# A change to a kernel

A Trainium2 kernel in raw Bass. Each change is traced through the code before it is run; then its result is given, and at the end why.

## The inputs

From the reference program:

~~~python
D_MODEL = 1024
BATCH = 1
SEQ = 512
DEPTH = 1
CTX_LEN = 256
GRID_W = 64
GLA_HEADS = 4
GLA_DK = 128
GLA_DV = 256
GLA_RANK = 16
GLA_TAU = 16.0
GLA_CHUNK = 64
GLA_QK = GLA_HEADS * GLA_DK
GLA_V = GLA_HEADS * GLA_DV
RET_HEADS = 4
RET_DK = 128
RET_DV = 256
RET_CHUNK = 128
RET_QK = RET_HEADS * RET_DK
RET_V = RET_HEADS * RET_DV
ROPE_BASE = 10000.0
N_GROUPS = 4
EXPERTS_PER_GROUP = 8
N_EXPERTS = N_GROUPS * EXPERTS_PER_GROUP
TOP_K = 2
EXPERT_FF = 256
MOE_BLOCK = 128
NORM_EPS = 1e-6
IN_SPLITS = (GLA_QK, GLA_QK, GLA_V, GLA_V, GLA_RANK, GLA_RANK,
             RET_QK, RET_QK, RET_V, RET_V, D_MODEL, D_MODEL)
IN_WIDTH = sum(IN_SPLITS)
PLE_DIM = 256
ROPE_THETA = 500000.0
EPS = 1e-6
NEG_INF = -1e30
MIX_WIDTH = D_MODEL
MLA_V_DIM = 64
MLA_NOPE_DIM = 64
MLA_ROPE_DIM = 32
MLA_QK_DIM = MLA_NOPE_DIM + MLA_ROPE_DIM
MLA_WIDTH = MIX_WIDTH // 2
MLA_HEADS = MLA_WIDTH // MLA_V_DIM
MLA_Q_RANK = 3 * D_MODEL // 8
MLA_KV_RANK = 4 * MLA_V_DIM
Q_BLOCK = 128
def setup_inputs(seed=0):
    out = dict(first_inputs(seed))
    for name, value in second_inputs(seed + 1).items():
        if name != "x":
            out[name + "_2"] = value
    return out
def setup_inputs(seed=0):
    import zlib
    import numpy as np
    out = dict(_drawn_inputs(seed))
    spreads = {}
    factors = {}
    for name, (base, spread) in spreads.items():
        noise = np.random.default_rng([zlib.crc32(name.encode()), seed]).standard_normal(out[name].shape)
        drawn = base * np.exp(spread * noise) if base else spread * noise
        out[name] = __import__('jax').numpy.asarray(drawn.astype(out[name].dtype))
    for name, factor in factors.items():
        out[name] = (out[name] * factor).astype(out[name].dtype)
    return out
~~~

## The kernel

This version passes the check below. Parts that the changes do not touch are left out, as marked.

~~~python
from contextlib import ExitStack
import itertools
import numpy as np
import concourse.bass as bass
from concourse import mybir
F32 = mybir.dt.float32
U32 = mybir.dt.uint32
I32 = mybir.dt.int32
ALU = mybir.AluOpType
ACT = mybir.ActivationFunctionType
AX = mybir.AxisListType
P = 128
D = 1024
KD = D // P
S = 512
# ... lines 16 to 18 left out
TOK = S + CT
NCH = TOK // P
WBLK = 512
H1 = 4
DK = 128
DV = 256
# ... lines 25 to 34 left out
class Env:
# ... lines 36 to 42 left out
        self.used = 0
# ... lines 44 to 46 left out
    def sb(self, name, shape, dt=F32):
        return self.ctx.enter_context(self.nc.sbuf_tensor(name, shape, dt))
    def sem(self, name):
        return self.ctx.enter_context(self.nc.semaphore(name))
    def again(self, name, n):
        if name not in self.shared:
            self.shared[name] = [self.sem(name), 0]
        sem, base = self.shared[name]
# ... lines 55 to 72 left out
def product_done(env, eng, t):
    eng.wait_ge(env.bank_full[t[0]], t[1] + 1)
def evacuated(env, eng, t):
    eng.wait_ge(env.bank_free[t[0]], t[1] + 1)
def load_blocks(env, sp, ahead=2, until=None):
    nc = env.nc
    ahead = 0 if env.hold else ahead
# ... lines 80 to 83 left out
        env.issued = b + 1
# ... lines 85 to 89 left out
        self.env, self.sem = env, env.again("dve_chain", 0)[0]
# ... lines 91 to 96 left out
        self.env, self.sem = env, env.again("dve_chain", 0)[0]
    def __call__(self, eng, steps, then=None):
        for ins in steps:
# ... lines 100 to 106 left out
def col(env, name, j=0, n=1):
# ... lines 108 to 120 left out
def stage_modulation(env, rows):
# ... lines 122 to 124 left out
    with ExitStack() as st:
        w = st.enter_context(nc.sbuf_tensor("ada_w", [P, ADA_FIRST, KD * WBLK], F32))
        row = st.enter_context(nc.sbuf_tensor("ada_row", [P, ADA_FIRST * WBLK], F32))
# ... lines 128 to 131 left out
        with nc.Block() as block:
# ... lines 133 to 157 left out
            def _(v):
# ... lines 159 to 164 left out
                nc.vector.tensor_tensor(
                    env.ada[:, 0:16, :], env.ps[:, t_col[0], 0:32].rearrange("p (j c) -> p j c", c=2),
                    col(env, "b_ada", 0, 16).unsqueeze(2).broadcast_to([P, 16, 2]), ALU.add).then_inc(
                    env.bank_free[t_col[0]], 1)
                evacuated(env, v, t_col)
                for n in range(2):
                    nc.vector.scalar_tensor_tensor(env.gain[:, n, :], env.ada[:, 8:16, n], 1.0,
                                                   col(env, "norm_mix", 0, 8), ALU.add, ALU.mult).then_inc(cols_done, 1)
# ... lines 173 to 187 left out
class LateModulation:
    def __init__(self, env, st, name):
        self.env, nc = env, env.nc
        self.w = st.enter_context(nc.sbuf_tensor(name + "_w", [P, 3, KD * WBLK], F32))
        self.row = st.enter_context(nc.sbuf_tensor(name + "_row", [P, ADA_LATER * WBLK], F32))
# ... lines 193 to 197 left out
        self.diag_set, self.col_set = env.sem(name + "_diag_set"), env.sem(name + "_col_set")
        self.tiles = []
    def load(self, sp, first, last):
        env, nc = self.env, self.env.nc
        if first == 0:
            nc.sync.dma_start(self.brow[:].rearrange("p g d -> p (g d)"),
                              env.dram["b_gates"].broadcast_to([P, 2 * D])).then_inc(self.b_in, 16)
# ... lines 205 to 212 left out
        env, t = self.env, self.tiles[n]
# ... lines 214 to 216 left out
        env, nc = self.env, self.env.nc
# ... lines 218 to 222 left out
    def columns_on_vector(self, v, t_bc):
        env, nc = self.env, self.env.nc
        v.wait_ge(self.b_in, self.b0 + 16)
        v.wait_ge(env.const_in, 48)
        wide = [P, 4, P]
        for n, t in enumerate(t_bc):
            product_done(env, v, t)
            if n // 2 in (0, 3):
                gate, cs = n // 6, slice(n % 2 * WBLK, (n % 2 + 1) * WBLK)
                nc.vector.tensor_tensor(env.gates[:, gate, cs], env.ps[:, t[0], :], self.brow[:, gate, cs],
                                        ALU.add).then_inc(env.bank_free[t[0]], 1)
# ... lines 234 to 238 left out
            nc.vector.tensor_tensor(spread, env.ps[:, t[0], :].rearrange("p (j q) -> p j q", q=P),
                                    env.ident[:].unsqueeze(1).broadcast_to(wide), ALU.mult).then_inc(env.bank_free[t[0]], 1)
# ... lines 241 to 243 left out
        nc.vector.tensor_tensor(env.ada[:, 24:40, 0], env.ada[:, 24:40, 0], col(env, "b_ada", 24, 16),
                                ALU.add).then_inc(self.diag_set, 1)
        v.wait_ge(self.diag_set, 1)
        nc.vector.scalar_tensor_tensor(env.gain[:, 2, :], env.ada[:, 32:40, 0], 1.0,
                                       col(env, "norm_ffn", 0, 8), ALU.add, ALU.mult).then_inc(self.cols_done, 1)
        v.wait_ge(self.cols_done, self.cols0 + 1)
class NormRows:
    def __init__(self, env, st, name, src, nt, xn):
        self.env, self.src, self.nt, self.xn = env, src, nt, xn
# ... lines 253 to 258 left out
    def on_scalar(self, act):
# ... lines 260 to 264 left out
        nc.scalar.activation(self.rs[:], self.ss[:], ACT.Sqrt, scale=1.0 / D, bias=self.env.eps[:, 0:1]).then_inc(self.rms_done, 1)
        act.wait_ge(self.inv_done, self.r0 + 1)
        for t in range(1, self.nt, 2):
            nc.scalar.activation(self.xn[:, t, :], self.src(t), ACT.Copy, scale=self.ss[:, t:t + 1]).then_inc(self.done, 1)
# ... lines 269 to 276 left out
class TileNorm:
    def __init__(self, env, st, name, gain, shift=None, rows=None, row=None):
        self.env, self.gain, self.shift = env, gain, shift
# ... lines 280 to 284 left out
            self.rows = [xn[:, t, :] for t in range(NT)]
        self.sq_done, self.sq0 = env.again("norm_sq", NT)
        self.rms_done, self.r0 = env.again("norm_rms", NT)
# ... lines 288 to 293 stand in the diff
        nc = self.env.nc
        nc.scalar.activation(self.rows[t], self.env.h[:, t, :], ACT.Square, accum_out=self.ss[:, t, :]).then_inc(self.sq_done, 1)
        act.wait_ge(self.sq_done, self.sq0 + t + 1)
        nc.scalar.activation(self.rs[:, t, :], self.ss[:, t, :], ACT.Sqrt, scale=1.0 / D,
                             bias=self.env.eps[:, 0:1]).then_inc(self.rms_done, 1)
    def rows_on_vector(self, v, t):
# ... lines 300 to 303 left out
        if self.row is not None and t < GT:
# ... lines 305 to 309 left out
        env, nc = self.env, self.env.nc
        pe.wait_ge(self.done, self.done0 + t + 1)
        for half, tl in enumerate(self.tiles[t]):
# ... lines 313 to 315 left out
                                         self.rows[t][:, (4 * half + j) * P:(4 * half + j + 1) * P], env.ident[:])
            mm.then_inc(env.bank_full[tl[0]], 1)
    def columns_on_scalar(self, act, t):
# ... lines 319 to 325 stand in the diff
                ins = nc.scalar.activation(out, got, ACT.Copy, scale=self.gain(j))
            else:
                ins = nc.scalar.activation(out, got, ACT.Identity, scale=self.gain(j), bias=self.shift(j))
        ins.then_inc(env.bank_free[tl[0]], 1)
    def columns_on_vector(self, v, t):
# ... lines 331 to 337 stand in the diff
                ins = nc.vector.tensor_scalar(out, got, self.gain(j), None, ALU.mult)
            else:
                ins = nc.vector.tensor_scalar(out, got, self.gain(j), self.shift(j), ALU.mult, ALU.add)
        ins.then_inc(env.bank_free[tl[0]], 1)
    def columns_ready(self, eng, t):
        for tl in self.tiles[t]:
            evacuated(self.env, eng, tl)
def stage_norm(env, name, src, parts, dst, store=None, made=None):
    nc = env.nc
    nt = sum(p[1] for p in parts)
    work = [(p, j, env.tile()) for p in parts for j in range(KD)]
    with ExitStack() as st:
# ... lines 350 to 352 left out
        with nc.Block() as block:
# ... lines 354 to 362 left out
            def _(act):
                if made is None:
                    rows.on_scalar(act)
                for (t0, n, gain, shift), j, t in work[1::2]:
                    product_done(env, act, t)
                    out, got = dst[:, j, t0 * P:(t0 + n) * P], env.ps[:, t[0], 0:n * P]
                    if shift is None:
                        ins = nc.scalar.activation(out, got, ACT.Copy, scale=gain(j))
                    else:
                        ins = nc.scalar.activation(out, got, ACT.Identity, scale=gain(j), bias=shift(j))
                    ins.then_inc(env.bank_free[t[0]], 1)
            @block.vector
            def _(v):
                if made is None:
                    rows.on_vector(v)
                for (t0, n, gain, shift), j, t in work[0::2]:
                    product_done(env, v, t)
                    out, got = dst[:, j, t0 * P:(t0 + n) * P], env.ps[:, t[0], 0:n * P]
                    if shift is None:
                        ins = nc.vector.tensor_scalar(out, got, gain(j), None, ALU.mult)
                    else:
                        ins = nc.vector.tensor_scalar(out, got, gain(j), shift(j), ALU.mult, ALU.add)
                    ins.then_inc(env.bank_free[t[0]], 1)
# ... lines 386 to 395 left out
def project(env, pe, t, out, w, lo, hi, rhs):
    bank_ready(env, pe, t)
    for k in range(KD):
        mm = env.nc.tensor.matmul(out, w[:, k, lo:hi], rhs(k), start=(k == 0), stop=(k == KD - 1))
    mm.then_inc(env.bank_full[t[0]], 1)
def chunks(ap):
    return ap.rearrange("p (c t) -> p c t", t=P)
def stage_gla_project(env, B):
    nc, dram = env.nc, env.dram
    hT = env.hT
# ... lines 406 to 412 left out
    for half in range(2):
        v_t.append([(t, env.tile()) for t in range(NCH)])
        b_v.append(env.take_block(v_t[half][-1][1]))
    lr_in, keep_set, e_done, ln_done, g_done, c_done = (
        env.sem(n) for n in ("lr_in", "keep_set", "gate_exp", "gate_ln", "gate_log", "gate_sum"))
    with ExitStack() as st:
# ... lines 419 to 421 left out
        gate = st.enter_context(nc.sbuf_tensor("gate_log", [P, 2 * H1, TOK], F32))
        ea = B.sum
        keep = st.enter_context(nc.sbuf_tensor("keep", [P, TOK], F32))
        with nc.Block() as block:
# ... lines 426 to 431 left out
            def _(act):
                for j, t in enumerate(q_t):
                    product_done(env, act, t)
                    nc.scalar.activation(B.q[:, j, :], env.ps[:, t[0], :], ACT.Copy, scale=DK ** -0.5).then_inc(
# ... lines 436 to 440 left out
                for n, (i, lo, w, t) in enumerate(z_t):
                    evacuated(env, act, t)
                    nc.scalar.activation(ea[:, i, lo:lo + w], ea[:, i, lo:lo + w], ACT.Exp, scale=-1.0).then_inc(e_done, 1)
# ... lines 444 to 446 left out
                for half in range(2):
                    for i, t in v_t[half]:
                        product_done(env, act, t)
                        nc.scalar.activation(B.v[:, i, half * WBLK:(half + 1) * WBLK], env.ps[:, t[0], :],
                                             ACT.Copy).then_inc(env.bank_free[t[0]], 1)
# ... lines 452 to 518 left out
    for hd in range(H1):
# ... lines 520 to 744 left out
def stage_branch(env, name, oT, yT, first, late=None):
    nc, hT = env.nc, env.hT
# ... lines 747 to 835 left out
def stage_ret_project(env, R):
    nc, hT, dram = env.nc, env.hT, env.dram
# ... lines 838 to 844 left out
    for half in range(2):
# ... lines 846 to 900 left out
def by_token(env, pe, t, n, w, i, lo=0):
# ... lines 902 to 906 left out
def stage_ret_core(env, R, oT):
# ... lines 908 to 917 left out
    with ExitStack() as stk:
# ... lines 919 to 928 left out
        with nc.Block() as block:
# ... lines 930 to 1002 left out
            def _(pe):
# ... lines 1004 to 1012 left out
                for hd in range(H1):
# ... lines 1014 to 1021 left out
                    for I, t in enumerate(ov):
                        bank_ready(env, pe, t)
                        out, ts = env.ps[:, t[0], 0:DV], slice(I * P, (I + 1) * P)
# ... lines 1025 to 1042 left out
        N = TileNorm(env, st, name, gain, shift)
        tl = [env.tiles(2)]
# ... lines 1045 to 1097 left out
def stage_rownorm(env, name, dst, row_name, store=None, stored=None):
# ... lines 1099 to 1105 left out
    with ExitStack() as st:
        row = st.enter_context(nc.sbuf_tensor(name + "_row", [P, D], F32))
        sq = st.enter_context(nc.sbuf_tensor(name + "_sqs", [P, 2, D], F32))
# ... lines 1109 to 1142 left out
NE = NG * EPG
# ... lines 1144 to 1148 left out
PICKS = 2
EB = P // 2
LATER = (PICKS * S - PICKS) // EB + 1
NEB = NE + LATER
NB = NEB // 2
# ... lines 1154 to 1157 left out
ROUND = 6
UNUSED = 8192.0
GUW = KD * 2 * EF
def stage_router(env, E):
# ... lines 1162 to 1164 left out
    with ExitStack() as st:
# ... lines 1166 to 1168 left out
        before, row_no, block_no = T("before", [P, P]), T("row_no", [P, ROWB]), T("block_no", [P, NB])
# ... lines 1170 to 1177 left out
        starts, at = T("starts", [P, NE]), T("at", [P, NT, NE])
# ... lines 1179 to 1182 left out
        used, order_e = T("used", [P, LATER]), T("order_e", [P, NEB])
        jump, beyond = T("jump", [P, NE]), T("beyond", [P, NT, NE])
        with nc.Block() as block:
# ... lines 1186 to 1234 left out
            def _(v):
                step = Group(env)
                V = nc.vector
                ts = range(NT)
# ... lines 1239 to 1324 left out
def stage_experts(env, E):
# ... lines 1326 to 1333 left out
    with ExitStack() as st:
        T = lambda n, s, d=F32: st.enter_context(nc.sbuf_tensor("ex_" + n, s, d))
        idx, to = T("idx", [P, SLOT], U32), T("to", [P, SLOT], U32)
        spare = env.hT[:].rearrange("p k t -> p (k t)")
# ... lines 1338 to 1345 left out
        with nc.Block() as block:
# ... lines 1347 to 1380 left out
            def _(sp):
                def expert(at):
                    return nc.sync.value_load(E.block_expert[0:1, bass.ds(at, 1)], min_val=0, max_val=NE - 1)
                def load(i, n, slots, lo, hi, got):
                    for h in range(2):
# ... lines 1386 to 1388 left out
                        if n % 3 and h == n % 3 % 2:
                            used = nc.sync.value_load(E.later_used[0:1, bass.ds(4 * i + 2 * (n // 3) + h, 1)],
# ... lines 1391 to 1406 left out
                used = nc.sync.value_load(E.later_used[0:1, 0:1], min_val=0, max_val=1)
# ... lines 1408 to 1423 left out
            def _(pe):
# ... lines 1425 to 1472 left out
                last = NB // ROUND - 1
# ... lines 1474 to 1484 left out
            def _(act):
                def gate(i, s):
# ... lines 1487 to 1533 left out
def stage_expert_sum(env, E, row_name, gain):
    nc, dram = env.nc, env.dram
    got = [env.again(f"gathered{t}", 16 * PICKS)[0] for t in range(NT)]
    first_s, sum_s, sq_s, rms_s, inv_s, fin_s = (env.sem("es_" + n) for n in ("first", "sum", "sq", "rms", "inv", "fin"))
# ... lines 1538 to 1540 left out
    with ExitStack() as st:
# ... lines 1542 to 1546 left out
        N = TileNorm(env, st, "mix2", gain)
        for t in range(NT):
            N.tile()
        with nc.Block() as block:
# ... lines 1551 to 1617 left out
            def _(v):
                def summed(t):
# ... lines 1620 to 1649 left out
AH = 8
QR, KVR = 384, 256
CQ, CKV = QR // P, KVR // P
NOPE, ROT, VH = 64, 32, 64
QH = NOPE + ROT
DH = 64
def stage_second_project(env, M):
    nc, dram = env.nc, env.dram
    q_t, k_t, r_t = env.tiles(4), env.tiles(4), env.tiles(8)
    v_t, c_t = env.tiles(NT), env.tiles(NT)
# ... lines 1660 to 1662 left out
    with ExitStack() as st:
# ... lines 1664 to 1666 left out
        with nc.Block() as block:
# ... lines 1668 to 1673 left out
            def _(act):
                for j, t in enumerate(q_t + k_t):
                    product_done(env, act, t)
                    nc.scalar.activation(M.dqk[:, j, :], env.ps[:, t[0], :], ACT.Copy,
                                         scale=DH ** -0.5 if j < 4 else 1.0).then_inc(env.bank_free[t[0]], 1)
# ... lines 1679 to 1707 left out
def stage_latent_expand(env, M):
    nc, dram = env.nc, env.dram
    c_t = env.tiles(CQ + CKV)
# ... lines 1711 to 1798 left out
def stage_attention(env, M, mixT, sq):
# ... lines 1800 to 1814 left out
    with ExitStack() as st:
# ... lines 1816 to 1820 left out
        with nc.Block() as block:
# ... lines 1822 to 1826 left out
            def _(v):
                v.wait_ge(mask_in, 16)
                for s in range(ns + 3):
                    if s < ns:
                        kind, hp, qt = steps[s]
                        for a in both:
# ... lines 1833 to 1837 left out
                            else:
                                if sem_of(s) >= 2:
                                    v.wait_ge(ex_s, 2 * (sem_of(s) - 2) + a + 1)
                                nc.vector.tensor_tensor_reduce(sm[:, s % 2, a, :], env.ps[:, t[0], :], mask[:, qt, :],
                                                               1.0, NEG, ALU.add, ALU.max, mx[:, s, a:a + 1]).then_inc(
# ... lines 1843 to 1866 left out
            def _(act):
                for s in range(ns + 3):
# ... lines 1869 to 1878 left out
                    if 2 <= s < ns + 2:
                        u = s - 2
                        for a in both:
# ... lines 1882 to 1884 left out
                            nc.scalar.activation(pt[:, u % 2, a, :], env.ps[:, tr[u][a][0], :], ACT.Copy).then_inc(
# ... lines 1886 to 1931 left out
PH = 8
PK = 128
HALF = 64
TK = 16
SLOTS = PH * TK
STAIRS = ((0, 1, 16, 0), (1, 3, 8, 16), (4, 4, 4, 40), (8, 8, 1, 56))
NCAND = 64
RING = 8
GT = 2
DT = NT - GT
DS = DT * P
GRP = KD
GROUPS = DS // GRP
PAIRS = PK // 2
QUAD = 4
QUADS = PK // QUAD
UBUF = 4
GBUF = 4
# ... lines 1950 to 1955 stand in the diff
def stage_memory(env, mixT, sq, gain):
    nc, dram = env.nc, env.dram
    head_tiles = lambda: env.tiles(PH)
# ... lines 1959 to 1974 left out
    u_t = env.tiles(TABLE[0])
    s_t.append(score_tiles())
    u_t += env.tiles(TABLE[1] - TABLE[0])
    s_t.append(score_tiles())
    u_t += env.tiles(TABLE[3] - TABLE[1])
    key_t, c_t = env.tiles(2), []
    for n in range(GROUPS):
        c_t.append(env.tiles(2))
        if n < EARLY:
            u_t += env.tiles(beside(n)[1] - beside(n)[0])
    turns = list(env.turns)
    OUT = [0, 1, 2, 3]
    rms_s, inv_s, query_in = env.sem("ao_rms"), env.sem("ao_inv"), [env.sem(f"pm_query_in{n}") for n in range(2)]
    u_in, u0 = zip(*(env.again(f"table_in{n}", 16 * PAIRS // UBUF) for n in range(UBUF)))
    (w_got, w0), (v_got, v0) = (zip(*(env.again(f"table_in{n}", c) for n in ns)) for ns, c in (
        ((0, 1), 16 * QUADS // 2), ((2, 3), 16 * PAIRS // 2)))
# ... lines 1991 to 2007 stand in the diff
        table = C[:].rearrange("p t a -> p (t a)")
        coef, gate = T("coef", [P, GT, SLOTS]), T("gate", [P, GT, SLOTS])
        rows = T("rows", [P, GT, SLOTS], U32)
        iota = T("iota", [P, PK])
        rs, iv = T("mix_rs", [P, NT, 2]), T("mix_iv", [P, NT, 2])
        sizes = itertools.accumulate((0, 2 * PH * PK, SLOTS * TK, 2 * PH * PK, KD * WBLK, PH * S, PK, 2 * DT * SLOTS, DT * SLOTS,
                                      2 * SLOTS, 2 * SLOTS, 2 * SLOTS, PH * NCAND, SLOTS, SLOTS, 2 * SLOTS, 2 * SLOTS,
                                      SLOTS, 3 * SLOTS, 2 * SLOTS, 2 * SLOTS, 2 * SLOTS, 2 * PH))
        (sc1, eq1, sc0, query_w, qp, keys, pairs, late_gate, v, ix, ixf, cand, top, pos, ab, abf, posf, runs, place, pick,
         ex, sm) = (table[:, lo:hi] for lo, hi in itertools.pairwise(sizes))
        by_head = lambda x: x.rearrange("p (a h k) -> p a h k", h=PH, k=TK)
        qp = qp.rearrange("p (h s) -> p h s", s=S)
        sc = [x.rearrange("p (a h k) -> p a h k", a=2, k=PK) for x in (sc0, sc1)]
        pairs = pairs.rearrange("p (t a s) -> p t a s", t=DT, a=2)
        late_gate = late_gate.rearrange("p (t s) -> p t s", t=DT)
        v, ixf, abf, runs, place, ex = (by_head(x) for x in (v, ixf, abf, runs, place, ex))
        ix, ab = by_head(ix.bitcast(U32)), by_head(ab.bitcast(U32))
# ... lines 2025 to 2031 stand in the diff
        at += UBUF * 2 * D
        g = [table[:, at + n * 2 * DS:at + (n + 1) * 2 * DS] for n in range(GBUF)]
        g_groups = range(at // (GRP * PK), (at + GBUF * 2 * DS) // (GRP * PK))
        at += GBUF * 2 * DS
        xg = table[:, at:at + GT * D].rearrange("p (t d) -> p t d", t=GT)
        at += GT * D
        keyT = table[:, at:at + 3 * DS].rearrange("p (k t) -> p k t", k=3)
        assert at == (GROUPS - 1) * GRP * PK
        row = table[:, at:at + D]
        query_blocks = [x.rearrange("p (k n) -> p k n", k=KD) for x in (query_w, table[:, (EARLY + 4) * D:(EARLY + 8) * D])]
        late_rows = table[:, (EARLY + 8) * D:(EARLY + 10) * D]
# ... lines 2043 to 2050 stand in the diff
                for half in o_t[-1]:
                    product_done(env, pool, half[-1])
                for n in range(2 * GT * SLOTS):
                    if n < GT * SLOTS:
                        name, t, j = "peer_u", n // SLOTS, n % SLOTS
                        if n == 0:
                            pool.wait_ge(rows_s, 1)
                        elif n == SLOTS // 2:
                            pool.wait_ge(rows_s, 2)
                        elif n == SLOTS:
                            pool.wait_ge(rows_s, 3)
                    else:
                        name, t, j = "peer_v", n % GT, n // GT - SLOTS
                    if n >= RING:
                        pool.wait_ge(used, n - RING + 1)
                    nc.gpsimd.indirect_dma_start(ring[n % RING], None, dram[name], bass.IndirectOffsetOnAxis(
                        ap=rows[:, t, j:j + 1], axis=0)).then_inc(got[n % RING], 16)
            @block.sync
            def _(sp):
                load_blocks(env, sp, 0)
                nc.sync.dma_start(row, dram["g_ffn_row"].broadcast_to([P, D])).then_inc(row_in, 16)
# ... lines 2072 to 2075 left out
                nc.sync.dma_start(iota[:], dram["row_numbers"]).then_inc(in_s, 16)
                def store(n):
                    for t in u_t[2 * n:2 * n + 2]:
                        evacuated(env, sp, t)
                    nc.sync.dma_start(dram["g_dram"][n // 2][:, n % 2 * 2 * DS:(n % 2 + 1) * 2 * DS], g[n % GBUF]).then_inc(
                        g_out[n % GBUF], 16)
                for n in range(PAIRS):
                    if n == UBUF // 2:
                        product_done(env, sp, q_t[2][-1])
                    if n >= UBUF:
                        product_done(env, sp, u_t[2 * (n - UBUF) + 1])
                    nc.sync.dma_start(u[n % UBUF], dram["peer_uT"][n]).then_inc(u_in[n % UBUF], 16)
                    if n >= UBUF:
                        store(n - UBUF)
                for n in range(PAIRS - UBUF, PAIRS):
# ... lines 2091 to 2106 stand in the diff
            @block.tensor
            def _(pe):
                def out_products(i, half):
# ... lines 2110 to 2125 left out
                def queries(part, first, last):
                    for t in range(first, last):
                        N.columns_ready(pe, t)
                    for hd, tl in enumerate(q_t[part]):
# ... lines 2130 to 2136 stand in the diff
                            tl, r = s_t[t][hg][half], slice(half * HALF, (half + 1) * HALF)
                            bank_ready(env, pe, tl)
                            for n in range(4):
                                hd = 4 * hg + n
                                evacuated(env, pe, q_t[min(t, 2)][hd])
                                mm = nc.tensor.matmul(env.ps[:, tl[0], n * PK:(n + 1) * PK], qp[r, hd, t * P:(t + 1) * P],
                                                      keys[r, :], start=True, stop=True)
                            mm.then_inc(env.bank_full[tl[0]], 1)
                def scores(first, last):
                    for m in range(first, last):
# ... lines 2147 to 2159 stand in the diff
                                                  B[:, 4 * half + j, :], start=True, stop=True)
                        mm.then_inc(env.bank_full[tl[0]], 1)
                out_products(0, 0)
# ... lines 2163 to 2186 left out
                for tl, of in zip(key_t, ([pairs[:, :, 0, :], pairs[:, :, 1, :]], [late_gate])):
                    bank_ready(env, pe, tl)
                    for n, src in enumerate(of):
                        for t in range(DT):
                            mm = nc.tensor.transpose(env.ps[:, tl[0], n * DS + t * P:n * DS + (t + 1) * P],
# ... lines 2192 to 2199 left out
                for m in range(PK):
# ... lines 2201 to 2203 left out
                    pe.wait_ge(w_done, m + 1)
                    for k in range(2 * DT):
                        at = m % QUAD * DS + k // 2 * P
# ... lines 2207 to 2209 left out
                    mm.then_inc(out_done, 1)
            @block.scalar
            def _(act):
# ... lines 2213 to 2217 left out
                def queries(part, first, last, heads=range(PH)):
                    for hd in heads:
                        tl = q_t[part][hd]
                        product_done(env, act, tl)
                        nc.scalar.activation(qp[:, hd, first * P:last * P], env.ps[:, tl[0], 0:(last - first) * P],
                                             ACT.Copy).then_inc(env.bank_free[tl[0]], 1)
                def key_scores(t):
                    if t >= 2:
                        act.wait_ge(top_s, t - 1)
                    for hg in range(2):
                        for half in range(2):
                            tl = s_t[t][hg][half]
                            product_done(env, act, tl)
                            nc.scalar.activation(sc[t % 2][:, half, 4 * hg:4 * hg + 4, :],
                                                 env.ps[:, tl[0], :].rearrange("p (h k) -> p h k", k=PK),
                                                 ACT.Copy).then_inc(env.bank_free[tl[0]], 1)
# ... lines 2234 to 2236 left out
                def scores(first, last):
                    for m in range(first, last):
                        n = m // 2
                        if n >= GBUF:
                            act.wait_ge(g_out[n % GBUF], 16 * (n // GBUF))
                        product_done(env, act, u_t[m])
# ... lines 2243 to 2253 stand in the diff
                    for half, tl in enumerate(c_t[n]):
                        product_done(env, act, tl)
                        nc.scalar.activation(C[:, n * GRP + half * 4:n * GRP + half * 4 + 4, :],
                                             env.ps[:, tl[0], :].rearrange("p (t m) -> p t m", t=4),
                                             ACT.Copy).then_inc(env.bank_free[tl[0]], 1)
                product_done(env, act, t_ss)
                nc.scalar.activation(rs[:], env.ps[:, t_ss[0], 0:2 * NT].rearrange("p (t k) -> p t k", k=2), ACT.Sqrt,
                                     scale=1.0 / (AH * VH), bias=env.eps[:, 0:1]).then_inc(env.bank_free[t_ss[0]], 1)
# ... lines 2262 to 2271 left out
                queries(1, 1, 2, range(4, PH))
# ... lines 2273 to 2284 left out
                exponentials(3)
                for tl, lo, hi in zip(key_t, (0, 2), (2, 3)):
                    product_done(env, act, tl)
# ... lines 2288 to 2297 stand in the diff
            def _(ve):
                V = nc.vector
                chain = Group(env)
                dots = itertools.count()
                def dot():
                    n = next(dots)
                    if n < GT * SLOTS:
                        t, r = n // SLOTS, n % RING
                        ve.wait_ge(got[r], got0[r] + 16 * (n // RING) + 16)
                        V.tensor_tensor_reduce(ring[r], ring[r], xg[:, t, :], 1.0, 0.0,
                                               ALU.mult, ALU.add, coef[:, t, n % SLOTS:n % SLOTS + 1]).then_inc(used, 1)
                    return n
                def group(eng, steps):
# ... lines 2311 to 2330 stand in the diff
                    for kind, tl in enumerate(o_t[i][half]):
                        product_done(env, ve, tl)
                        if kind:
                            evacuated(env, ve, o_t[i][half][0])
                        V.scalar_tensor_tensor(env.h[:, i, cs], env.ps[:, tl[0], :], iv[:, i, kind:kind + 1],
                                               env.h[:, i, cs], ALU.mult, ALU.add).then_inc(env.bank_free[tl[0]], 1)
# ... lines 2337 to 2352 left out
                def finish(t):
                    to = gate[:, t, :] if t < GT else late_gate[:, t - GT, :]
# ... lines 2355 to 2357 left out
                    group(ve, [V.tensor_tensor(to.rearrange("p (h k) -> p h k", k=TK), ex[:, t % 2],
                                               sm[:, 1, :].unsqueeze(2).broadcast_to([P, PH, TK]), ALU.mult)])
                    ve.sem_inc(gate_s, 1)
                def rank(t, h0, h1, aside=None):
# ... lines 2362 to 2385 left out
                    if h1 == PH:
                        V.tensor_tensor(ex[:, t % 2], top, top[:, :, 0:1].broadcast_to([P, PH, TK]), ALU.subtract).then_inc(top_s, 1)
# ... lines 2388 to 2393 left out
                    first, second, at, r = place[:, 0, ns], place[:, 1, ns], posf[:, ns], [runs[:, k, ns] for k in range(3)]
# ... lines 2395 to 2417 left out
                def beside_first(at):
                    if at == "second":
# ... lines 2420 to 2422 left out
                    elif at == "pairs":
                        row_of(2)
                def beside_second(at):
                    nonlocal gathering
                    if at == "first":
# ... lines 2428 to 2430 left out
                    elif at == "second":
                        row_of(3)
                        gathering = True
                    elif at == "place":
# ... lines 2435 to 2440 left out
                rank(0, 0, PH // 2, beside_first)
                rank(0, PH // 2, PH, beside_second)
                for t in range(1, NT):
                    ranked_scores(t)
                    rank(t, 0, PH)
                    finish(t - 1)
                finish(NT - 1)
                ranked = done = dot() + 1
                for n in range(EARLY):
# ... lines 2450 to 2460 stand in the diff
                    n = m // QUAD
                    if m % QUAD == 0:
# ... lines 2463 to 2475 stand in the diff
                    V.tensor_tensor(env.h[:, t, cs], env.h[:, t, cs], env.ps[:, OUT[n], :], ALU.add).then_inc(sum_s, 1)
def stage_embedding(env, gain):
    nc, dram = env.nc, env.dram
    in_s, in0 = env.again("proj_in", 16)
    row_in, run16 = env.again("row_in", 16)
    sum_s, sq_s, rms_s, inv_s, done = (env.sem("pl_" + n) for n in ("sum", "sq", "rms", "inv", "done"))
    out_s, out0 = env.again("row_out", 16 * NT)
    with ExitStack() as st:
        T = lambda n, s: st.enter_context(nc.sbuf_tensor("pl_" + n, s, F32))
        gate, proj, row = T("gate", [P, NT, D]), T("proj", [P, NT, D]), T("row", [P, D])
        ss, rs = T("ss", [P, NT]), T("rs", [P, NT])
        N = TileNorm(env, st, "ple", gain)
# ... lines 2488 to 2495 left out
        with nc.Block() as block:
            @block.sync
            def _(sp):
                load_blocks(env, sp)
                nc.sync.dma_start(proj[:], dram["p_dram"].rearrange("(t p) d -> p t d", p=P)).then_inc(in_s, 16)
                nc.sync.dma_start(row[:], dram["g_final_row"].broadcast_to([P, D])).then_inc(row_in, 16)
# ... lines 2502 to 2506 left out
            def _(act):
# ... lines 2508 to 2514 left out
                for t in range(NT):
# ... lines 2516 to 2519 left out
                    act.wait_ge(sum_s, 4 * t + 4)
                    nc.scalar.activation(gate[:, t, :], env.h[:, t, :], ACT.Square, accum_out=ss[:, t:t + 1]).then_inc(sq_s, 1)
# ... lines 2522 to 2525 left out
            def _(v):
# ... lines 2527 to 2535 left out
                for t in range(NT):
                    for half, tl in enumerate(g_t[t]):
                        cs = slice(half * WBLK, (half + 1) * WBLK)
                        evacuated(env, v, tl)
                        nc.vector.tensor_tensor(gate[:, t, cs], gate[:, t, cs], proj[:, t, cs], ALU.mult).then_inc(sum_s, 1)
                        v.wait_ge(sum_s, 4 * t + 2 * half + 1)
                        nc.vector.tensor_tensor(env.h[:, t, cs], env.h[:, t, cs], gate[:, t, cs], ALU.add).then_inc(sum_s, 1)
# ... lines 2543 to 2567 left out
def first_mixer(env):
# ... lines 2569 to 2572 left out
    env.sel = mod.enter_context(nc.sbuf_tensor("ada_sel", [P, P + 2], F32))
    env.silu_c = mod.enter_context(nc.sbuf_tensor("silu_c", [P, KD, 32], F32))
    with ExitStack() as tok:
        env.hctx = tok.enter_context(nc.sbuf_tensor("ctx_tok", [P, NCT, D], F32))
# ... lines 2577 to 2583 left out
    with ExitStack() as own:
        A = lambda n, s: own.enter_context(nc.sbuf_tensor(n, s, F32))
        B = Bufs()
        B.q, B.k, B.v = A("gla_q", [P, H1, S]), A("gla_k", [P, H1, TOK]), A("gla_v", [P, NCH, D])
        B.sum, B.tot = A("gla_sum", [P, 2 * H1, TOK]), A("gla_tot", [P, 2 * H1, NCH])
# ... lines 2589 to 2593 left out
    with ExitStack() as own:
        A = lambda n, s: own.enter_context(nc.sbuf_tensor(n, s, F32))
# ... lines 2596 to 2603 left out
    env.hold = True
# ... lines 2605 to 2608 left out
def first_experts(env):
    nc = env.nc
    with ExitStack() as own:
        E = Bufs()
        E.weight = own.enter_context(nc.sbuf_tensor("pick_weight", [P, PICKS, NT], F32))
        E.pos = own.enter_context(nc.sbuf_tensor("pick_row", [P, PICKS, NT], U32))
        E.row_token = own.enter_context(nc.sbuf_tensor("row_token", [P, NB], U32))
        E.row_place = own.enter_context(nc.sbuf_tensor("row_place", [P, NB], U32))
        E.later_used = own.enter_context(nc.sbuf_tensor("later_used", [P, LATER], I32))
        E.block_expert = own.enter_context(nc.sbuf_tensor("block_expert", [P, NEB], I32))
        ring = ExitStack()
# ... lines 2620 to 2629 left out
def second_block(env):
# ... lines 2631 to 2633 left out
    with ExitStack() as own:
        A = lambda n, s: own.enter_context(nc.sbuf_tensor(n, s, F32))
# ... lines 2636 to 2648 left out
        env = Env(nc, ctx, dram)
        env.ps = ctx.enter_context(nc.psum_tensor("ps", [P, 8, WBLK], F32))
        env.bank_full = [env.sem(f"bank_full{b}") for b in range(8)]
        env.bank_free = [env.sem(f"bank_free{b}") for b in range(8)]
        env.w_loaded = [env.sem(f"w_loaded{b}") for b in range(2)]
        env.y_set = env.sem("y_set")
        env.const_in, env.const_set, env.x_in = env.sem("const_in"), env.sem("const_set"), env.sem("x_in")
        env.ident = env.sb("ident", [P, P])
        env.cols = env.sb("cols", [P, NCOL])
        env.ones = env.sb("ones", [P, P])
        env.eps = env.sb("eps", [P, 1])
        env.ada = env.sb("ada", [P, 48, 2])
        env.gain = env.sb("gain", [P, 3, 8])
        env.hT = env.sb("hT", [P, KD, TOK])
        env.h = env.sb("h_tok", [P, NT, D])
        env.wring = env.sb("wring", [P, 2, KD * WBLK])
        gates = ctx.enter_context(ExitStack())
        env.gates = gates.enter_context(nc.sbuf_tensor("gates", [P, 2, D], F32))
# ... lines 2667 to 2680 left out
def columns(a):
    return a.reshape(-1, P).T
# ... lines 2683 to 2692 left out
    for half, pos in enumerate((np.repeat(np.arange(S // 64), 64), np.tile(np.arange(64), S // 64))):
# ... lines 2694 to 2721 left out
    for name, rows, width, first, rot in (("mla", QH, QH, NOPE, ROT), ("dil", P, DH, 0, DH // 4)):
        half = rot // 2
# ... lines 2724 to 2745 left out
        first, second, over = ((n * P + p) for n in (2 * g, 2 * g + 1, NE // 2 + g))
# ... lines 2747 to 2808 left out
~~~

## The check

Each version is built for the chip and then run in the instruction-level simulator with its race detector on. The run must end, and the outputs must be finite and agree with the reference within bounds. A version can fail by a data race, a semaphore race, a deadlock, NaN or inf, wrong values, a read of memory that it has not written, or a refusal by the build. The simulator fills memory that was never written with NaN and refuses most reads of bytes that still belong to an earlier tile. The race detector takes semaphore waits and drains, with what follows from them, as order. Queue order serves between TensorE's matmuls and transposes, except in the row-tile case below; on another engine it does not order a compute instruction's write after an earlier compute instruction's read, whatever the distance. It also counts as data races, when nothing orders them, two engines on one PSUM bank and 32-partition quadrant, reads included; two matmuls from different row tiles of one tiling mode into one bank and quadrant; and two Pool instructions in which different Q7 cores both read or both write the same 16 partitions, the cores being counted from each operand's start partition. A wait on an engine's compute instruction covers its earlier compute instructions. Most reads of SBUF or PSUM bytes last written under another tensor's name are refused, padding included.

## Change 1, to the kernel above

~~~diff
--- before.py
+++ after.py
@@ -288,6 +288,7 @@
         self.inv_done, self.i0 = env.again("norm_inv", NT)
         self.done, self.done0 = env.again("norm_xn", NT)
         self.tiles = []
+        self.columns = lambda j, t: env.hT[:, j, t * P:(t + 1) * P]
     def tile(self):
         self.tiles.append(self.env.tiles(2))
     def rows_on_scalar(self, act, t):
@@ -319,7 +320,7 @@
         env, nc, tl = self.env, self.env.nc, self.tiles[t][0]
         product_done(env, act, tl)
         for j in range(4):
-            out, got = env.hT[:, j, t * P:(t + 1) * P], env.ps[:, tl[0], j * P:(j + 1) * P]
+            out, got = self.columns(j, t), env.ps[:, tl[0], j * P:(j + 1) * P]
             if self.row is not None and t < GT:
                 ins = nc.scalar.activation(out, got, ACT.Copy)
             elif self.shift is None:
@@ -331,7 +332,7 @@
         env, nc, tl = self.env, self.env.nc, self.tiles[t][1]
         product_done(env, v, tl)
         for j in range(4, KD):
-            out, got = env.hT[:, j, t * P:(t + 1) * P], env.ps[:, tl[0], (j - 4) * P:(j - 3) * P]
+            out, got = self.columns(j, t), env.ps[:, tl[0], (j - 4) * P:(j - 3) * P]
             if self.row is not None and t < GT:
                 ins = nc.vector.tensor_copy(out, got)
             elif self.shift is None:
@@ -1950,6 +1951,7 @@
 TABLE = (8, 32, 60, 90)
 EARLY = 19
 FILL = 2
+AHEAD = 4
 def beside(n):
     at = lambda k: TABLE[3] + (PK - TABLE[3]) * k // EARLY
     return at(n), at(n + 1)
@@ -1991,17 +1993,20 @@
     got, got0 = zip(*(env.again(f"gathered{r}", 16 * 2 * GT * SLOTS // RING) for r in range(RING)))
     g_out = [env.sem(f"pm_g_out{n}") for n in range(GBUF)]
     in_s, top_s, exp_s, rows_s, gate_s = (env.sem("pm_" + n) for n in ("in", "top", "exp", "rows", "gate"))
-    used, ab_done, b_done, act_s, coef_s, w_done, out_done, sum_s = (env.sem("pm_" + n) for n in (
-        "used", "onehot", "gated", "gelu", "coef", "weighted", "out", "sum"))
+    used, ab_done, act_s, coef_s, w_done, out_done, sum_s = (env.sem("pm_" + n) for n in (
+        "used", "onehot", "gelu", "coef", "weighted", "out", "sum"))
     v_pairs = dram["peer_v"].rearrange("(a c b) d -> c a (b d)", c=PAIRS, b=2)
     ring = [env.wring[:, r // 4, r % 4 * D:(r % 4 + 1) * D] for r in range(RING)]
     spare = env.hT[:].rearrange("p k t -> p (k t)")
     vr = [spare[:, n * 2 * D:(n + 1) * 2 * D] for n in range(2)]
     W = [spare[:, (4 + n) * D:(5 + n) * D] for n in range(2)]
+    early_cols, late_cols = (spare[:, lo * D:(lo + 2) * D].rearrange("p (k t) -> p k t", t=DS) for lo in (0, 4))
+    def columns(t):
+        cols = early_cols if t < GT else late_cols
+        return cols[:, :, t % GT * P:(t % GT + 1) * P]
     def one_hots(n):
-        if n < EARLY:
-            return [env.hT[:, :, lo + n % 2 * P:lo + (n % 2 + 1) * P] for lo in (S, 0)]
-        return [spare[:, (lo + n % 2) * D:(lo + n % 2 + 1) * D].rearrange("p (t a) -> p t a", a=PK) for lo in (0, 2)]
+        at = n % 2 * 2 * D
+        return [spare[:, at + i * D:at + (i + 1) * D].rearrange("p (t a) -> p t a", a=PK) for i in range(2)]
     with ExitStack() as st:
         T = lambda n, s, d=F32: st.enter_context(nc.sbuf_tensor("pm_" + n, s, d))
         C = T("coef_table", [P, DS, PK])
@@ -2025,7 +2030,7 @@
         cand = cand.rearrange("p (h k) -> p h k", h=PH)
         top, posf = (x.rearrange("p (h k) -> p h k", h=PH) for x in (top, posf))
         pos = pos.bitcast(U32).rearrange("p (h k) -> p h k", h=PH)
-        eq = (env.hT[:, :, S:].rearrange("p h (k j) -> p h k j", j=TK), eq1.rearrange("p (h k j) -> p h k j", h=PH, j=TK))
+        eq = (spare[:, 2 * D:4 * D].rearrange("p (h k j) -> p h k j", h=PH, j=TK), eq1.rearrange("p (h k j) -> p h k j", h=PH, j=TK))
         pick, sm = pick.rearrange("p (a n) -> p a n", a=2), sm.rearrange("p (a h) -> p a h", a=2)
         at = EARLY * GRP * PK
         u = [table[:, at + n * 2 * D:at + (n + 1) * 2 * D] for n in range(UBUF)]
@@ -2043,8 +2048,8 @@
         N = TileNorm(env, st, "ffn2", gain, rows=[xg[:, t, :] if t < GT else late_rows[:, (t - GT) * D:(t - GT + 1) * D]
                                                   for t in range(NT)], row=row)
         N.tiles = n_t
+        N.columns = lambda j, t: columns(t)[:, j, :]
         row_in, row0 = env.again("row_in", 16)
-        wide = [P, GRP, PK]
         with nc.Block() as block:
             @block.gpsimd
             def _(pool):
@@ -2091,16 +2096,14 @@
                     store(n)
                 for n in range(GBUF):
                     sp.wait_ge(g_out[n], 16 * PAIRS // GBUF)
-                for t in c_t[EARLY - 1]:
-                    product_done(env, sp, t)
+                product_done(env, sp, u_t[-1])
                 for n in range(QUADS):
                     if n >= 2:
                         sp.wait_ge(out_done, QUAD * (n - 1))
                     nc.sync.dma_start(W[n % 2], dram["g_dram"][n]).then_inc(w_got[n % 2], 16)
-                    if n == 0:
-                        for t in c_t[-1]:
-                            product_done(env, sp, t)
                     for m in (2 * n, 2 * n + 1):
+                        if n == 0:
+                            product_done(env, sp, c_t[GROUPS - 2 + m][1])
                         if m >= 2:
                             sp.wait_ge(out_done, 2 * (m - 1))
                         nc.sync.dma_start(vr[m % 2], v_pairs[m]).then_inc(v_got[m % 2], 16)
@@ -2130,7 +2133,7 @@
                         if hd % 4 == 0:
                             pe.wait_ge(query_in[hd // 4], 16)
                         project(env, pe, tl, env.ps[:, tl[0], 0:(last - first) * P], query_blocks[hd // 4], hd % 4 * P,
-                                (hd % 4 + 1) * P, lambda k: env.hT[:, k, first * P:last * P])
+                                (hd % 4 + 1) * P, lambda k: late_cols[:, k, :] if first >= GT else columns(first)[:, k, :])
                 def key_scores(t):
                     for hg in range(2):
                         for half in range(2):
@@ -2147,13 +2150,11 @@
                         tl, n = u_t[m], m // 2
                         pe.wait_ge(u_in[n % UBUF], u0[n % UBUF] + 16 * (n // UBUF + 1))
                         w_u = u[n % UBUF][:, m % 2 * D:(m % 2 + 1) * D].rearrange("p (k i) -> p k i", k=KD)
-                        project(env, pe, tl, env.ps[:, tl[0], 0:DS], w_u, 0, P, lambda k: env.hT[:, k, GT * P:S])
+                        project(env, pe, tl, env.ps[:, tl[0], 0:DS], w_u, 0, P, lambda k: late_cols[:, k, :])
                 def coefficients(n):
                     A, B = one_hots(n)
-                    pe.wait_ge(ab_done, 3 * n + 3)
                     for half, tl in enumerate(c_t[n]):
-                        if half:
-                            pe.wait_ge(b_done, n + 1)
+                        pe.wait_ge(ab_done, 2 * n + half + 1)
                         bank_ready(env, pe, tl)
                         for j in range(4):
                             mm = nc.tensor.matmul(env.ps[:, tl[0], j * PK:(j + 1) * PK], A[:, 4 * half + j, :],
@@ -2243,11 +2244,6 @@
                         nc.scalar.activation(g[n % GBUF][:, m % 2 * DS:(m % 2 + 1) * DS], env.ps[:, u_t[m][0], 0:DS],
                                              ACT.Gelu).then_inc(env.bank_free[u_t[m][0]], 1)
                 def coefficients(n):
-                    B = one_hots(n)[1]
-                    act.wait_ge(ab_done, 3 * n + 1)
-                    for j in range(4, GRP):
-                        ins = nc.scalar.activation(B[:, j, :], B[:, j, :], ACT.Copy, scale=keyT[:, 2, n * GRP + j:n * GRP + j + 1])
-                    ins.then_inc(b_done, 1)
                     if n in g_groups:
                         for k in range(GBUF):
                             act.wait_ge(g_out[k], 16 * PAIRS // GBUF)
@@ -2288,10 +2284,10 @@
                     nc.scalar.activation(keyT[:, lo:hi, :], env.ps[:, tl[0], 0:(hi - lo) * DS].rearrange(
                         "p (k t) -> p k t", t=DS), ACT.Copy).then_inc(env.bank_free[tl[0]], 1)
                 for n in range(GROUPS):
-                    if n == EARLY:
+                    coefficients(n)
+                    if n == EARLY - 1:
                         act.wait_ge(used, GT * SLOTS)
                         nc.scalar.activation(coef[:], coef[:], ACT.Gelu).then_inc(act_s, 1)
-                    coefficients(n)
                     if n < EARLY:
                         scores(*beside(n))
             @block.vector
@@ -2311,20 +2307,17 @@
                     chain(eng, steps, dot if gathering else None)
                 def one_hot(n):
                     A, B = one_hots(n)
-                    ts = slice(n * GRP, (n + 1) * GRP)
                     if n in (0, 1):
                         for tl in key_t:
                             evacuated(env, ve, tl)
-                    elif n == EARLY:
-                        product_done(env, ve, u_t[-1])
                     else:
                         product_done(env, ve, c_t[n - 2][1])
-                    key = lambda k: keyT[:, k, ts].unsqueeze(2).broadcast_to(wide)
-                    V.tensor_tensor(B, iota[:].unsqueeze(1).broadcast_to(wide), key(1), ALU.is_equal).then_inc(ab_done, 1)
-                    V.tensor_tensor(A, iota[:].unsqueeze(1).broadcast_to(wide), key(0), ALU.is_equal).then_inc(ab_done, 1)
-                    ve.wait_ge(ab_done, 3 * n + 1)
-                    V.tensor_tensor(B[:, 0:4, :], B[:, 0:4, :], keyT[:, 2, n * GRP:n * GRP + 4].unsqueeze(2).broadcast_to([P, 4, PK]),
-                                    ALU.mult).then_inc(ab_done, 1)
+                    key = lambda k, j: keyT[:, k, n * GRP + j:n * GRP + j + 1]
+                    for j in range(GRP):
+                        V.tensor_scalar(A[:, j, :], iota[:], key(0, j), None, ALU.is_equal)
+                        ins = V.tensor_scalar(B[:, j, :], iota[:], key(1, j), key(2, j), ALU.is_equal, ALU.mult)
+                        if j % 4 == 3:
+                            ins.then_inc(ab_done, 1)
                 gathering = False
                 def out_sums(i, half):
                     cs = slice(half * WBLK, (half + 1) * WBLK)
@@ -2450,11 +2443,27 @@
                     one_hot(n)
                     while done < ranked + (GT * SLOTS - ranked) * (n + 1) // EARLY:
                         done = dot() + 1
+                summed = 0
+                def value_sums(last):
+                    nonlocal summed
+                    for n in range(summed, last):
+                        k, t = GT * SLOTS + n, n % GT
+                        r = k % RING
+                        ve.wait_ge(got[r], got0[r] + 16 * (k // RING) + 16)
+                        ve.wait_ge(used, k - 1)
+                        V.scalar_tensor_tensor(env.h[:, t, :], ring[r], coef[:, t, n // GT:n // GT + 1], env.h[:, t, :],
+                                               ALU.mult, ALU.add).then_inc(used, 1)
+                    summed = last
                 for n in range(EARLY, GROUPS):
                     one_hot(n)
-                ve.wait_ge(act_s, 1)
-                V.tensor_tensor(coef[:], coef[:], gate[:], ALU.mult).then_inc(coef_s, 1)
-                ve.wait_ge(coef_s, 1)
+                    if n == EARLY + 1:
+                        ve.wait_ge(act_s, 1)
+                        V.tensor_tensor(coef[:], coef[:], gate[:], ALU.mult).then_inc(coef_s, 1)
+                        ve.wait_ge(coef_s, 1)
+                        value_sums(AHEAD)
+                    elif n > EARLY + 1:
+                        value_sums(summed + 1)
+                ahead = summed
                 for tl in c_t[-1]:
                     evacuated(env, ve, tl)
                 for m in range(PK):
@@ -2463,13 +2472,7 @@
                         ve.wait_ge(w_got[n % 2], w0[n % 2] + 16 * (n // 2 + 1))
                     here = W[n % 2][:, m % QUAD * DS:(m % QUAD + 1) * DS]
                     V.tensor_tensor(here, here, C[:, :, m], ALU.mult).then_inc(w_done, 1)
-                    for t in range(GT):
-                        k = GT * SLOTS + GT * m + t
-                        r = k % RING
-                        ve.wait_ge(got[r], got0[r] + 16 * (k // RING) + 16)
-                        ve.wait_ge(used, k - 1)
-                        V.scalar_tensor_tensor(env.h[:, t, :], ring[r], coef[:, t, m:m + 1], env.h[:, t, :],
-                                               ALU.mult, ALU.add).then_inc(used, 1)
+                    value_sums(ahead + (GT * SLOTS - ahead) * (m + 1) // PK)
                 ve.wait_ge(out_done, PK)
                 for n in range(2 * DT):
                     t, cs = GT + n // 2, slice((n % 2) * WBLK, (n % 2 + 1) * WBLK)
~~~

### Trace

1. Hunks in order.
 - TileNorm gains `self.columns`, defaulting to the old hT slice; both column evacuations use it.
 - `AHEAD = 4` is added.
 - Semaphore `b_done` goes. `early_cols`, `late_cols` and `columns(t)` split hT, and `one_hots` gets a new layout.
 - `eq[0]` moves to `spare[2D:4D]`.
 - `N.columns` is overridden and `wide` goes.
 - Sync: new waits before the W and vr loads.
 - PE: new `rhs` operands in queries and scores; `coefficients` waits `ab_done >= 2n+half+1`.
 - Act: the B scaling goes; the Gelu of `coef` moves to just after `coefficients(18)`.
 - Vector: per-column `tensor_scalar` one-hots; value sums partly start before the last loop.

2. hT layout. TOK = 768 and KD = 8, so spare has 6144 floats, which is 6 D. early_cols is 0..2D, eq[0] is 2D..4D (PH*TK*TK = 2048 floats, fits), and late_cols is 4D..6D. one_hots takes 0..2D for even n and 2D..4D for odd n. vr[0] and vr[1] take the same two ranges, while W[0] and W[1] take 4D..6D. Query part 0 reads tile 0 and part 1 reads tile 1, each P wide; the last part reads late_cols whole, 256 wide. Shapes match the output widths.

3. Does one_hot(0) overwrite early_cols while PE still reads queries? It waits `evacuated(env, ve, tl)` for key_t, whose transposes PE issues after the queries. That closes it. Scores running beside the groups read only late_cols, which no one_hots touches.

4. Does the W load hit late_cols while scores read them? Sync waits `product_done(env, sp, u_t[-1])`, the last score tile, and before that all `g_out`. Closed. vr[0] waits for c_t[30][1], the last reader of range 0..2D; vr[1] waits for c_t[31][1], the last reader of 2D..4D. Closed too.

5. Operands of the new one-hots. `V.tensor_scalar(B[:, j, :], iota[:], key(1, j), key(2, j), ALU.is_equal, ALU.mult)` has [P,1] fp32 pointer scalars of one dtype, which the Trainium skill's page on DVE scalar operands requires of two pointer scalars. The result is (iota == key1) * gate, the old value. Everything is fp32 in SBUF. Reuse of a slot waits for c_t[n-2][1] full. Legal and right in value.

6. Semaphore count of ab_done: two per group, at j = 3 and j = 7. For n = 0, half 0 waits 1 and half 1 waits 2; for n = 16, 33 and 34; for n = 31, 63 and 64. The increment sits on B's instruction and covers A's earlier ones. PE reads columns 0..3 or 4..7 accordingly, so its operands are safe.

7. The removed waits must be listed. PE used to wait `ab_done, 3 * n + 3`, i.e. all Vector work of the group, before half 0. Act used to wait for `ab_done, 3 * n + 1` and did its own keyT reads in its own stream before evacuating. Both are gone. Question: does anything rely on the whole one_hot(n) being finished before act writes C? This depends on where keyT lies.

8. Address of keyT. `at` starts at EARLY*GRP*PK = 19*1024 = 19456. UBUF*2*D adds 8192, giving 27648. GBUF*2*DS adds 2048, giving 29696. GT*D adds 2048, giving 31744. keyT = table[31744:32512], and the assert that `at` equals 31*1024 agrees. GROUPS = 256/8 = 32, so keyT lies inside C's group 31, whose half 0 is 31744..32256 and half 1 is 32256..32768.

9. Group 31, by hand. Vector at j = 3 raises ab_done to 63, then issues j = 4..7, reading key(0,j) at 31744 + 248 + j = 31996..31999 and key(1,j) at 32000 + 248 + j = 32252..32255. Both ranges are in half 0. PE half 0 waits only ab_done >= 63 and a bank freed earlier by act, does four matmuls, and raises bank_full. Act then passes `product_done(env, act, tl)` and writes `C[:, n * GRP + half * 4:n * GRP + half * 4 + 4, :]`, table 31744..32256. No wait in that path refers to Vector's j = 4..7; the g_groups wait applies to 27 and 28 only and concerns DMA. Act's write and Vector's scalar reads of keyT are therefore unordered.

10. Could a missing line order them? The act `coefficients` body and the PE one are fully printed in the diff and its continuation, apart from nothing between wait and evacuation. Vector's next action after one_hot(31) is value_sums, then evacuated(c_t[-1]); that orders later Vector work, not these reads. Half 1 is ordered, since PE waits 64 there. The unordered pair stands.

11. Gelu move. Vector finishes all 256 dots in its n = 18 trip, and they need only gathers and no act work, so act's `used >= 256` cannot deadlock. Vector waits act_s at n = 20, after one_hot(20), which needs only c_t[18]. coef is written in full before the Gelu.

12. value_sums. At n = 20 it reaches 4, and eleven more groups (21..31) take it to 15. The last loop ends at 15 + 241*128//128 = 256. k = 256+n, t = n%2, column n//2: the pool's own mapping. `used >= k-1` covers the previous sum into the same h row; ring reuse on the pool waits used >= n-7. Order and values hold.

13. The other table tenants: xg at groups 29 and 30 is last read by dots, before one_hot(19); the u buffers, groups 19..26, are last read by PE scores before c_t[19] is full. Both closed.

14. Weighing. Layout, counts and value sums hold. The one fault is the halved ab_done wait letting act evacuate group 31 half 0 over keyT while Vector still reads keys of columns 4..7. It is missing an order on every schedule, so the race detector is expected to report it; a wrong value would need act to overtake in time, which is less sure.

Verdict before the run: it fails with a data race (chance of passing: 4 in 100).

### Result

The version failed with a data race.

~~~text
RaceCondition: Single-core race (core 0)
WRITE(pm_coef_table) without proper synchronization with prior op READ(pm_coef_table) which is DVE instruction #2785, but this WRITE is only synchronized with DVE instructions through #2784.
Prior Instruction I-16964 : DVE TensorScalarPtr out=[dt.float32@hT_set+2560:[[6144, 128], [1, 128]]] in=[dt.float32@pm_iota_set:[[128, 128], [1, 128]], dt.float32@pm_coef_table_set+31996:[[32768, 128], [1, 1]]] op0=AluOpType.is_equal reverse0=False op1=AluOpType.bypass reverse1=False apply_transpose=False is_tensor_scalar_addr=False is_scalar_tensor_tensor=False is_tensor_tensor_scan=False negate_second_output=False 
Current Instruction I-15014 : ACT Activation wait:S[bank_full2]>=103 out=[dt.float32@pm_coef_table_set+31744:[[32768, 128], [1, 512]]] in=[dt.float32@ps_set+1024:[[4096, 128], [1, 512]], 0, 1, 0] func=ActivationFunctionType.Copy  update:S[bank_free2]++1
~~~

## Trying a fix

Step 9 found this. The prior DVE read at 31996 is `key(0, 4)` of group 31; the current ACT write of 512 at 31744 is half 0. The repair must put that write after `ab_done` reaches 64; a wait in act leaves PE's early start.

~~~diff
--- before.py
+++ after.py
@@ -2245,4 +2245,6 @@
                                              ACT.Gelu).then_inc(env.bank_free[u_t[m][0]], 1)
                 def coefficients(n):
+                    if n == GROUPS - 1:
+                        act.wait_ge(ab_done, 2 * GROUPS)
                     if n in g_groups:
                         for k in range(GBUF):
~~~

The 64th increment of `ab_done` sits on column 7 of group 31, after every Vector read of `keyT`, so both writes of act into group 31 follow them. `one_hot(31)` waits only for `c_t[29][1]`, so no cycle forms, and no increment comes after 64. Other groups do not overlap `keyT`. The remaining risk is a second fault hidden behind the first, in the moved hT regions or the early value sums. Chance of passing: 88 in 100.

The patched version passed the check.

The run confirms that this wait orders the reported pair and that nothing else was reported; the patched version was not run on a chip. It is a cure with no surplus order: `key(1, 7)` at 32255 is itself in half 0. It gives up only ACT's overlap of that evacuation with Vector's columns 4 to 7. A full wait in PE's `coefficients` for the last group would also serve, at the cost of PE's early start.

## Why change 1 failed

The rule that decides is the check's: a write needs a wait or a drain, with what follows from them, after another engine's earlier read of the same bytes. Before the change, `pe.wait_ge(ab_done, 3 * n + 3)` supplied it for both halves, through PE's matmuls and `product_done`.

The Trainium skill's architecture page calls unsynchronised access by independent engines a real hazard. On a chip ACT could replace a key before it is read and spoil a one-hot column (not run).

The trace in hindsight. The trace's forecast was right, with the reported cause. Steps 7, 8 and 9 decide it and hold: the list of removed waits, the place of `keyT` and the unordered pair. The result settles step 10's doubt whether anything else orders the pair. The patched version, which adds only one wait, agrees with steps 3, 4 and 11 to 13, which found no race or deadlock in the hT layout, the Gelu move, the early value sums and the other table tenants. Its pass does not settle them for a chip.

To carry over. When one wait for a whole group is split into waits for its halves, check what else the old wait ordered, above all a later engine's write over operands, such as per-column scalars, that the producer's second half still reads.
